# A change to a kernel

A Trainium2 kernel in Tile. Each change is traced through the code before it is run; then its result is given, and at the end why.

## The inputs

From the reference program:

~~~python
D_MODEL = 1024
BATCH = 1
SEQ = 256
DEPTH = 2
D_MIX = D_MODEL
EPS = 1e-6
D_A = D_MIX // 2
HD_A = 64
H_A = D_A // HD_A
DILATED_CFGS = ((128, 1), (512, 4), (2048, 16))
Q_BLOCK = 128
NUM_BUCKETS = 32
REL_MAX_DIST = 1024
D_B = D_MIX // 4
HD_B = 64
H_B = D_B // HD_B
MLSTM_CHUNK = 64
D_C = D_MIX - D_A - D_B
HD_C = 64
H_C = D_C // HD_C
GDN_CHUNK = 64
CONV_W = 5
_SIZES = (D_A, D_A, D_A, D_A,
          D_B, D_B, D_B, 4 * H_B, D_B, D_B,
          3 * D_C, 4 * H_C, D_C)
N_IN = sum(_SIZES)
kernel_name = 'hybrid_dilated_mlstm_gdn_encoder'
_drawn_inputs = setup_inputs
def setup_inputs(seed: int = 0) -> dict:
    key = jax.random.key(seed)
    ks = jax.random.split(key, 14)
    nrm = jax.random.normal
    x = nrm(ks[0], (BATCH, SEQ, D_MODEL), jnp.float32)
    norm_w = 1.0 + 0.02 * nrm(ks[1], (DEPTH, D_MODEL), jnp.float32)
    w_in = nrm(ks[2], (DEPTH, D_MODEL, N_IN), jnp.float32) * D_MODEL ** -0.5
    w_out = nrm(ks[3], (DEPTH, D_MIX, D_MODEL), jnp.float32) * D_MIX ** -0.5
    qk_norm_w = 1.0 + 0.02 * nrm(ks[4], (DEPTH, 2, HD_A), jnp.float32)
    rel_bias = 0.1 * nrm(ks[5], (NUM_BUCKETS, H_A), jnp.float32)
    mlstm_i_bias = 0.1 * nrm(ks[6], (DEPTH, 2, H_B), jnp.float32)
    mlstm_f_bias = 3.0 + 3.0 * jax.random.uniform(ks[7], (DEPTH, 2, H_B), jnp.float32)
    mlstm_norm_w = 1.0 + 0.02 * nrm(ks[8], (DEPTH, HD_B), jnp.float32)
    gdn_conv_w = nrm(ks[9], (DEPTH, CONV_W, 3 * D_C), jnp.float32) * CONV_W ** -0.5
    gdn_a_log = jnp.log(jax.random.uniform(ks[10], (DEPTH, 2, H_C), jnp.float32, 1.0, 16.0))
    dt = jnp.exp(jax.random.uniform(ks[11], (DEPTH, 2, H_C), jnp.float32, np.log(1e-3), np.log(1e-1)))
    gdn_dt_bias = dt + jnp.log(-jnp.expm1(-dt))
    gdn_norm_w = 1.0 + 0.02 * nrm(ks[12], (DEPTH, HD_C), jnp.float32)
    return {'x': x, 'norm_w': norm_w, 'w_in': w_in, 'w_out': w_out, 'qk_norm_w': qk_norm_w,
            'rel_bias': rel_bias, 'mlstm_i_bias': mlstm_i_bias, 'mlstm_f_bias': mlstm_f_bias,
            'mlstm_norm_w': mlstm_norm_w, 'gdn_conv_w': gdn_conv_w, 'gdn_a_log': gdn_a_log,
            'gdn_dt_bias': gdn_dt_bias, 'gdn_norm_w': gdn_norm_w}
def setup_inputs(seed=0):
    import zlib
    import numpy as np
    out = dict(_drawn_inputs(seed))
    spreads = {}
    factors = {'qk_norm_w': 8.0,
     'rel_bias': 6.601,
     'mlstm_i_bias': 8.0,
     'mlstm_norm_w': 6.281,
     'gdn_norm_w': 7.025}
    for name, (base, spread) in spreads.items():
        noise = np.random.default_rng([zlib.crc32(name.encode()), seed]).standard_normal(out[name].shape)
        drawn = base * np.exp(spread * noise) if base else spread * noise
        out[name] = __import__('jax').numpy.asarray(drawn.astype(out[name].dtype))
    for name, factor in factors.items():
        out[name] = (out[name] * factor).astype(out[name].dtype)
    return out
~~~

## The kernel

This version passes the check below.

~~~python
import numpy as np
from contextlib import ExitStack
import concourse.bass as bass
import concourse.tile as tile
from concourse import mybir
from concourse._compat import with_exitstack
F32 = mybir.dt.float32
F32R = mybir.dt.float32r
AF = mybir.ActivationFunctionType
OP = mybir.AluOpType
AX = mybir.AxisListType
DEPTH, S, DM, NCHUNK = 2, 256, 1024, 17
EPS = 1e-6
NEG = -3.0e38
V_LO = 3
WR, WL, WH = 3, 3, 3
WARM = 4
CHUNK_COLS = [3344, 3600, 3856, 1536, 1792, 2832, 3088, 4128,
              2048, 2304, 2560, 0, 256, 512, 768, 1024, 1280]
C_QKV, A_Z, B_O, B_Z, C_Z, B_Q, B_K, B_V, A_Q, A_K, A_V = 0, 3, 5, 6, 7, 8, 9, 10, 11, 13, 15
@with_exitstack
def hybrid_encoder(ctx: ExitStack, tc: tile.TileContext, I, out, dbg=None):
    nc = tc.nc
    V, A, G, T = nc.vector, nc.scalar, nc.gpsimd, nc.tensor
    pool = lambda name, bufs=1, **kw: ctx.enter_context(tc.tile_pool(name=name, bufs=bufs, **kw))
    cp = pool("consts")
    wp = pool("weights", 3)
    sb = pool("work")
    dp = pool("scratch", 1, space=bass.MemoryType.DRAM)
    pj = pool("proj", 2, space=bass.MemoryType.PSUM)
    pm = pool("mix", 4, space=bass.MemoryType.PSUM)
    pc = pool("chain", 2, space=bass.MemoryType.PSUM)
    def proj_ps(name):
        return pj.tile([128, 512], F32, tag="pj", name=name)
    def mix_ps(name):
        return pm.tile([128, 512], F32, tag="mx", name=name)
    def chain_ps(name):
        return pc.tile([128, 512], F32, tag="cx", name=name)
    LN, SI, SG = "natural_log_exp_and_others", "silu_and_others", "sigmoid_and_others"
    PHASES = (LN, SI, LN, SI, SG, LN)
    P_NORM, P_CONV, P_DECAY, P_Z, P_O, P_HEAD = range(6)
    phases = {}
    def act(phase, out, in_, func, **kw):
        k = (st["l"], phase)
        if k not in phases:
            phases[k] = [A.preload_act_table_set(PHASES[phase])], []
        ins = A.activation(out, in_, func, **kw)
        phases[k][1].append(ins)
        return ins
    def const(name, shape):
        t = cp.tile(shape, F32, name=name)
        nc.sync.dma_start(t, I[name])
        return t
    nw = const("nw", [128, DEPTH, 8])
    WGs = cp.tile([128, DEPTH, 8, 64], F32R, name="WGs")
    WGh = WGs[:, :, :, 0:32]
    WG = sb.tile([128, DEPTH, 8, 32], F32, tag="yb", name="WG")
    nc.sync.dma_start(WG, I["WG"])
    xT = sb.tile([128, 8, S], F32, name="xT")
    for i in range(4):
        nc.sync.dma_start(xT[:, 2 * i:2 * i + 2], I["xT"][:, 2 * i:2 * i + 2])
    ones = cp.tile([128, 1], F32, name="ones")
    V.memset(ones, 1.0)
    A.activation(WGh, WG, AF.Copy)
    V.tensor_tensor(WGs[:, :, :, 32:64], WG, WGh.bitcast(F32), op=OP.subtract)
    gt = cp.tile([128, 2, 2, 64], F32, name="gt")
    G.memset(gt, 0.0)
    zero = cp.tile([64, 1], F32, name="zero")
    G.memset(zero, 0.0)
    Tt = cp.tile([128, 2, 8, 64], F32, name="Tt")
    G.memset(Tt, 0.0)
    vb = cp.tile([128, 2, 4, 65], F32, name="vb")
    st = {"l": 0, "n": 0}
    def split_chunk(src, name, n):
        lo = wp.tile([128, 4, n], F32R, tag="wl", bufs=WL, name=f"wl{name}")
        hi = wp.tile([128, 4, n], F32R, tag="wh", bufs=WH, name=f"wh{name}")
        raw = wp.tile([128, 4, n], F32, tag="wr", bufs=WR, name=f"wr{name}")
        nc.sync.dma_start(raw, src)
        A.activation(hi, raw, AF.Copy)
        st["n"] += 1
        (V if st["n"] % V_LO == 0 else G).tensor_tensor(lo, raw, hi.bitcast(F32), op=OP.subtract)
        return hi, lo
    def project(src, name, n, out, nm, by_token, xh, xl, halves=(0, 1)):
        for i, q in enumerate(halves):
            hi, lo = split_chunk(src[:, 4 * q:4 * q + 4], f"{name}_{q}", n)
            for m in range(nm):
                ps = out[:, 256 * m:256 * m + 256]
                s = slice(128 * m, 128 * m + 128)
                for k in range(4):
                    f, e = i + m + k == 0, i == 1 and m == nm - 1 and k == 3
                    x0, x1 = xh(4 * q + k), xl(4 * q + k)
                    if by_token:
                        ops = ((x0[:, s], hi[:, k]), (x1[:, s], hi[:, k]), (x0[:, s], lo[:, k]))
                    else:
                        ops = ((hi[:, k, s], x0), (hi[:, k, s], x1), (lo[:, k, s], x0))
                    for j, (a, b) in enumerate(ops):
                        T.matmul(ps, a, b, start=f and j == 0, stop=e and j == 2, skip_group_check=True)
    def newton(r, v, tmp):
        V.tensor_tensor(tmp, r, r, op=OP.mult)
        V.scalar_tensor_tensor(tmp, tmp, -0.5, v, op0=OP.mult, op1=OP.mult)
        V.scalar_tensor_tensor(r, tmp, 1.5, r, op0=OP.add, op1=OP.mult)
    def rsqrt(phase, r, v, tmp):
        act(phase, r, v, AF.Ln)
        act(phase, r, r, AF.Exp, scale=-0.5)
        newton(r, v, tmp)
    def dump(name, ap):
        if dbg and name in dbg:
            nc.sync.dma_start(dbg[name], ap)
    xh = sb.tile([128, 8, S], F32R, name="xh")
    xl = sb.tile([128, 8, S], F32R, name="xl")
    def x_split(l, kt):
        if kt == 0:
            st["gq"] = mix_ps(f"gq{l}")
        ps = st["gq"]
        sq = sb.tile([128, S], F32, tag="xsq", bufs=2, name=f"xsq{l}_{kt}")
        A.activation(xh[:, kt], xT[:, kt], AF.Copy, scale=nw[:, l, kt:kt + 1])
        V.scalar_tensor_tensor(xl[:, kt], xT[:, kt], nw[:, l, kt:kt + 1], xh[:, kt].bitcast(F32),
                               op0=OP.mult, op1=OP.subtract)
        G.tensor_tensor(sq, xT[:, kt], xT[:, kt], op=OP.mult)
        for j, b in enumerate((xh, xl)):
            T.matmul(ps[0:64, :S], WGs[:, l, kt], b[:, kt], start=kt + j == 0, stop=kt + j == 8,
                     skip_group_check=True)
        T.matmul(ps[64:65, :S], ones, sq, start=kt == 0, stop=kt == 7, skip_group_check=True)
    warm = sb.tile([128, 512], F32, tag="yc", name="warm")
    G.memset(warm, 0.0)
    wps = proj_ps("warm_ps")
    for i in range(WARM):
        T.matmul(wps, warm[:, 0:128], warm, start=True, stop=True)
    for kt in range(8):
        x_split(0, kt)
    ident = const("ident", [128, 128])
    gb = const("gb", [128, DEPTH, 2, 32])
    sgn = const("sgn", [128, 32])
    sel = const("sel", [65, 33])
    cw = const("cw", [128, DEPTH, 6, 5])
    ind = const("ind", [128, 2])
    qkw = const("qkw", [128, DEPTH, 2])
    wq = cp.tile([128, DEPTH], F32, name="wq")
    V.scalar_tensor_tensor(wq, qkw[:, :, 0], 0.125, qkw[:, :, 1], op0=OP.mult, op1=OP.mult)
    late = {}
    for l in range(DEPTH):
        st["l"] = l
        qal, kal = (sb.tile([128, 4, S], F32R, tag=t, name=f"{n}{l}") for t, n in (("yh2", "qal"), ("yl2", "kal")))
        gr = sb.tile([65, S], F32, tag="mm", name=f"gr{l}")
        A.copy(gr, st["gq"][0:65, :S])
        gq = chain_ps(f"gqT{l}")[:, 0:80].rearrange("p (t c) -> p t c", t=2)
        for t in range(2):
            T.matmul(gq[:, t, 0:33], gr[:, 128 * t:128 * t + 128], sel, start=True, stop=True)
        v = sb.tile([128, 2], F32, tag="v2", name=f"v{l}")
        tmp = sb.tile([128, 2], F32, tag="t2", name=f"tmp{l}")
        rc = sb.tile([128, 2], F32, tag="rc", name=f"rc{l}")
        V.tensor_scalar(v, gq[:, :, 32], 1.0 / DM, EPS, op0=OP.mult, op1=OP.add)
        rsqrt(P_NORM, rc, v, tmp)
        rcx = sb.tile([128, 2, 128], F32, tag="hs", name=f"rcx{l}")
        V.tensor_copy(rcx, rc[:, :, None].to_broadcast([128, 2, 128]))
        rb_ps = chain_ps(f"rbp{l}")[:, :S]
        for t in range(2):
            T.matmul(rb_ps[:, 128 * t:128 * t + 128], rcx[:, t], ident, start=True, stop=True)
        rb = sb.tile([128, S], F32, name=f"rb{l}", tag="rb")
        A.copy(rb, rb_ps)
        dump(f"rb{l}", rb)
        def proj(c, fin, by_token):
            ps = proj_ps(f"p{l}_{c}")
            project(I["W"][l, c], f"{l}_{c}", 256, ps, 2, by_token, lambda k: xh[:, k], lambda k: xl[:, k])
            fin(ps.rearrange("p (m t) -> p m t", m=2))
        rb2 = rb[:, None, :].to_broadcast([128, 2, S])
        projT = lambda c, fin: proj(c, fin, False)
        projM = lambda c, fin: proj(c, fin, True)
        gy = sb.tile([128, 2, 32], F32, tag="gy", name=f"gy{l}")
        sp = sb.tile([128, 2, 32], F32, tag="sp", name=f"sp{l}")
        ec = sb.tile([128, 16], F32, tag="ec", name=f"ec{l}")
        act(P_NORM, ec, gb[:, l, 1, 0:16], AF.Exp)
        for t in range(2):
            V.scalar_tensor_tensor(gy[:, t], gq[:, t, 0:32], rc[:, t:t + 1], gb[:, l, 0],
                                   op0=OP.mult, op1=OP.add)
        V.tensor_tensor(gy, gy, sgn[:, None, :].to_broadcast([128, 2, 32]), op=OP.mult)
        act(P_NORM, sp, gy, AF.Abs)
        act(P_NORM, sp, sp, AF.Exp, scale=-1.0)
        act(P_NORM, sp, sp, AF.Ln, bias=1.0)
        V.scalar_tensor_tensor(sp, gy, 0.0, sp, op0=OP.max, op1=OP.add)
        gtv = gt.rearrange("p t w (d c) -> p w t d c", d=2)
        by_dir = lambda x, a: x[:, :, a:a + 16].rearrange("p t (d c) -> p t d c", d=2)
        V.scalar_tensor_tensor(sp[:, :, 0:16], sp[:, :, 0:16], -1.0,
                               ec[:, None, :].to_broadcast([128, 2, 16]), op0=OP.mult, op1=OP.mult)
        V.tensor_copy(gtv[:, 0, :, :, 0:8], by_dir(sp, 0))
        V.tensor_scalar(gtv[:, 1, :, :, 4:8], by_dir(sp, 16)[:, :, :, 4:8], -1.0, None, op0=OP.mult)
        V.tensor_copy(gtv[:, 1, :, :, 0:4], by_dir(gy, 16)[:, :, :, 0:4])
        ps = chain_ps(f"gt{l}")
        for w in range(2):
            for t in range(2):
                c0 = 256 * w + 128 * t
                T.transpose(ps[0:64, c0:c0 + 128], gt[:, t, w], ident)
        lg, dd = ps[0:64, 0:256], ps[0:64, 256:512]
        cum = sb.tile([64, S], F32, tag="cum", name=f"cum{l}")
        mm = sb.tile([64, S], F32, tag="mm", name=f"mm{l}")
        rt = sb.tile([128, S], F32, tag="rt", name=f"rt{l}")
        def scan(o, i, op):
            V.tensor_tensor_scan(o[0:32], zero[0:32].to_broadcast([32, S]), i[0:32], 0.0, OP.add, op)
            V.tensor_tensor_scan(o[32:64, ::-1], zero[32:64].to_broadcast([32, S]), i[32:64, ::-1], 0.0, OP.add, op)
        scan(cum, lg, OP.add)
        V.tensor_tensor(rt[0:64], dd, cum, op=OP.subtract)
        scan(mm, rt, OP.max)
        V.tensor_tensor(rt[64:128], mm, cum, op=OP.add)
        rows = dp.tile([16, 2, 128], F32, tag="rows", name=f"rows{l}")
        bcg = sb.tile([128, 8, S], F32, tag="u8a", name=f"bcg{l}")
        bcm = sb.tile([128, 8, S], F32, tag="u8b", name=f"bcm{l}")
        for d in range(2):
            for t in range(2):
                ts = slice(128 * t, 128 * t + 128)
                nc.sync.dma_start(rows[8 + 4 * d:12 + 4 * d, 1 - t], cum[32 * d + 4:32 * d + 8, ts])
        nc.sync.dma_start(bcg, rows[8:16].rearrange("r a b -> (r a b)").partition_broadcast(128))
        for d in range(2):
            for t in range(2):
                ts = slice(128 * t, 128 * t + 128)
                nc.sync.dma_start(rows[4 * d:4 * d + 4, 1 - t], mm[32 * d:32 * d + 4, ts])
        nc.sync.dma_start(bcm, rows[0:8].rearrange("r a b -> (r a b)").partition_broadcast(128))
        ps = chain_ps(f"rt{l}")
        for t in range(2):
            T.transpose(ps[:, 128 * t:128 * t + 128], rt[:, 128 * t:128 * t + 128], ident)
        col = sb.tile([128, 2, 128], F32, tag="col", name=f"col{l}")
        A.copy(col, ps[:, 0:256].rearrange("p (t c) -> p t c", t=2))
        dump(f"rt{l}", rt)
        cv = sb.tile([128, 4, S], F32, tag="cv", name=f"cv{l}")
        cin = sb.tile([128, 4, S + 4], F32, tag="x6", name=f"cin{l}")
        def conv(c, src, dst):
            G.memset(src[:, :, 0:2], 0.0)
            G.memset(src[:, :, S + 2:S + 4], 0.0)
            def fin(ps):
                V.tensor_tensor(src[:, :, 2:S + 2], ps, rb2, op=OP.mult)
                for j in range(5):
                    for m in range(2):
                        w = cw[:, l, 2 * c + m, j:j + 1]
                        if j == 0:
                            V.tensor_scalar(dst[:, m], src[:, m, 0:S], w, None, op0=OP.mult)
                        else:
                            V.scalar_tensor_tensor(dst[:, m], src[:, m, j:j + S], w, dst[:, m],
                                                   op0=OP.mult, op1=OP.add)
            projT(C_QKV + c, fin)
        for c in range(2):
            ch = cv[:, 2 * c:2 * c + 2]
            conv(c, cin[:, 2 * c:2 * c + 2], ch)
            act(P_CONV, ch, ch, AF.Silu)
        ss = chain_ps(f"ssc{l}")[:, 0:16].rearrange("p (t h) -> p t h", t=2)
        for c in range(2):
            sq = sb.tile([128, 2, S], F32, tag="sq2", bufs=2, name=f"csq{l}_{c}")
            act(P_DECAY, sq, cv[:, 2 * c:2 * c + 2], AF.Square)
            for m in range(2):
                for t in range(2):
                    T.matmul(ss[:, t, 4 * c + 2 * m:4 * c + 2 * m + 2], sq[:, m, 128 * t:128 * t + 128], ind,
                             start=True, stop=True)
        cs = sb.tile([128, 4, 2, 8], F32, tag="cs", name=f"cs{l}")
        vn, r2, r1, t8 = (cs[:, i] for i in range(4))
        V.tensor_scalar(vn, ss, EPS, None, op0=OP.add)
        V.reciprocal(r2, vn)
        rsqrt(P_DECAY, r1, vn, t8)
        V.tensor_scalar(r1[:, :, 0:4], r1[:, :, 0:4], 0.125, None, op0=OP.mult)
        V.tensor_tensor(r1[:, :, 4:8], r1[:, :, 4:8], vn[:, :, 4:8], op=OP.mult)
        V.tensor_scalar(r2[:, :, 0:4], r2[:, :, 0:4], 1.0 / 4096, None, op0=OP.mult)
        def decay(ph, e, d, r, cidx, sub):
            b = (bcm if sub else bcg)[:, r]
            for o, i, t in (((0, 256), (0, 256), 0), ((256, 384), (0, 128), 1)) if d == 0 else \
                    (((0, 128), (128, 256), 0), ((128, 384), (0, 256), 1)):
                V.tensor_scalar(e[:, o[0]:o[1]], b[:, i[0]:i[1]], col[:, t, cidx:cidx + 1], 0.0,
                                op0=OP.subtract if sub else OP.add, op1=OP.max if sub else OP.min)
            act(ph, e, e, AF.Exp, scale=-1.0 if sub else 1.0)
            dg = e[:, 128:384] if d == 0 else e[:, 0:256]
            sg = 1 if d == 0 else -1
            G.affine_select(dg, dg, [[0, 2], [sg, 128]], OP.is_ge, 0.0, base=0, channel_multiplier=-sg)
        def products(o, a, b, cols):
            for i, (x, y) in enumerate(((0, 0), (1, 0), (0, 1))):
                T.matmul(o, a[x][:, cols], b[y], start=i == 0, stop=i == 2)
        def gram(ks, qs, ps):
            rev = [q.rearrange("p (t c) -> p t c", t=2)[:, ::-1] for q in qs]
            for s in range(2):
                products(ps[:, 256 * s:256 * s + 256].rearrange("p (t c) -> p t c", t=2), ks, rev,
                         slice(128 * s, 128 * s + 128))
            return ps
        ch_, cl_ = (sb.tile([128, 4, S], F32R, tag=t, name=f"{n}{l}") for t, n in (("W", "cvh"), ("zbc", "cvl")))
        for c in (1, 0):
            cs_ = slice(2 * c, 2 * c + 2)
            A.activation(ch_[:, cs_], cv[:, cs_], AF.Copy)
            V.tensor_tensor(cl_[:, cs_], cv[:, cs_], ch_[:, cs_].bitcast(F32), op=OP.subtract)
        Mt = sb.tile([128, 8, 384], F32, tag="Mt", name=f"Mt{l}")
        At = sb.tile([128, 8, 384], F32, tag="At", name=f"At{l}")
        for h in range(4):
            for d in range(2):
                decay(P_DECAY, At[:, 4 * d + h], d, 4 * d + h, 32 * d + 4 + h, False)
        for h in range(4):
            hp = slice(64 * (h % 2), 64 * (h % 2) + 64)
            q, k = ([x[hp, m] for x in (ch_, cl_)] for m in (h // 2, 2 + h // 2))
            kk = gram(k, k, chain_ps(f"kk{l}_{h}"))
            qk = gram(k, q, chain_ps(f"qk{l}_{h}"))
            for d in range(2):
                n = 4 * d + h
                for s, a, b in ((0, 0, 256), (1, 256, 384)) if d == 0 else ((0, 0, 128), (1, 128, 384)):
                    w, r = slice(128 * d + a, 128 * d + b), r2[:, s, 4 + h:5 + h]
                    e = At[:, n, a:b]
                    V.scalar_tensor_tensor(Mt[:, n, a:b], kk[:, w], r, e, op0=OP.mult, op1=OP.mult)
                    V.scalar_tensor_tensor(e, qk[:, w], r, e, op0=OP.mult, op1=OP.mult)
        dump(f"Mt{l}", Mt)
        dump(f"At{l}", At)
        cn = sb.tile([128, 4, 2, 32], F32, tag="l1", name=f"cn{l}")
        xd = dp.tile([4, 16, 32, 32], F32, tag="xd", name=f"xd{l}")
        yd = dp.tile([2, 4, 16, 32, 16], F32, tag="yd", name=f"yd{l}")
        for g in range(4):
            gs = slice(32 * g, 32 * g + 32)
            V.transpose(cn[gs], Mt[gs, 0:4, 128:384].rearrange("p h (t c) -> p h t c", t=2)[:, :, :, gs])
            nc.sync.dma_start(xd[g, 0:8].rearrange("b r c -> r b c"), cn[gs].rearrange("p h t c -> p (h t) c"))
            for t in range(2):
                nc.sync.dma_start(xd[g, 8 + t:16:2].rearrange("b r c -> r b c"),
                                  Mt[gs, 4:8, 128 * t + 32 * g:128 * t + 32 * g + 32])
        X = sb.tile([128, 32, 32], F32, tag="x6", name=f"X{l}")
        Y = sb.tile([128, 32, 16], F32, tag="y4", name=f"Y{l}")
        lt = sb.tile([128, 16 * 16], F32, tag="l1", name=f"lt{l}")
        for p in range(2):
            nc.sync.dma_start(X[64 * p:64 * p + 64], xd.rearrange("g b r c -> (g b) r c"))
        G.memset(Y, 0.0)
        for p in range(2):
            G.memset(Y[64 * p:64 * p + 64].rearrange("p r c -> p (r c)")[:, 16 * p:512:33], 1.0)
        for j in range(31):
            a, b = 31 - j, j // 2 + 1
            t = lt[:, :a * b].rearrange("p (a b) -> p a b", b=b)
            V.tensor_tensor(t, X[:, j + 1:32, j:j + 1].to_broadcast([128, a, b]),
                            Y[:, j:j + 1, 0:b].to_broadcast([128, a, b]), op=OP.mult)
            V.tensor_tensor(Y[:, j + 1:32, 0:b], Y[:, j + 1:32, 0:b], t, op=OP.subtract)
        qka = sb.tile([128, 8, S], F32R, tag="u8a", name=f"qka{l}")
        qa, ka = (qka[:, 0:4], qal), (qka[:, 4:8], kal)
        sma = sb.tile([128, 4, 3, 2, 4], F32, tag="sma", name=f"sma{l}")
        rc64 = sb.tile([128, 2], F32, tag="rc64", name=f"rc64{l}")
        V.scalar_tensor_tensor(rc64, rc, 1.0 / 64, rc, op0=OP.mult, op1=OP.mult)
        by_head = lambda a: a[:, :, None].to_broadcast([128, 2, 4])
        for c in range(4):
            def fin(ps, c=c):
                sq = sb.tile([128, 512], F32, tag="sq2", bufs=2, name=f"asq{l}_{c}")
                A.activation(sq, ps.rearrange("p t d -> p (t d)"), AF.Square)
                v_, r_, t_ = (sma[:, c, i] for i in range(3))
                V.tensor_reduce(v_, sq.rearrange("p (t h d) -> p t h d", t=2, d=64), axis=AX.X, op=OP.add)
                V.tensor_tensor(v_, v_, by_head(rc64), op=OP.mult)
                V.tensor_scalar(v_, v_, EPS, None, op0=OP.add)
                rsqrt(P_DECAY, r_, v_, t_)
                V.tensor_tensor(r_, r_, by_head(rc), op=OP.mult)
                qm = sb.tile([128, 512], F32, tag="qm", bufs=2, name=f"qm{l}_{c}")
                V.tensor_tensor(qm.rearrange("p (g d) -> p g d", d=64), ps.rearrange("p t (h d) -> p (t h) d", d=64),
                                r_.rearrange("p t h -> p (t h)")[:, :, None].to_broadcast([128, 8, 64]), op=OP.mult)
                tp = mix_ps(f"qT{l}_{c}")
                for m in range(2):
                    for t in range(2):
                        T.transpose(tp[:, 256 * m + 128 * t:256 * m + 128 * t + 128],
                                    qm[:, 256 * t + 128 * m:256 * t + 128 * m + 128], ident)
                tv = tp.rearrange("p (m t) -> p m t", m=2)
                hi, lo = (x[:, 2 * (c % 2):2 * (c % 2) + 2] for x in (qa, ka)[c // 2])
                if c < 2:
                    A.activation(hi, tv, AF.Copy, scale=wq[:, l:l + 1])
                    V.scalar_tensor_tensor(lo, tv, wq[:, l:l + 1], hi.bitcast(F32), op0=OP.mult, op1=OP.subtract)
                else:
                    A.activation(hi, tv, AF.Copy)
                    V.tensor_tensor(lo, tv, hi.bitcast(F32), op=OP.subtract)
            projM(A_Q + c, fin)
        if l == 0:
            lnm = const("lnm", [128, 384])
        va = sb.tile([128, 2, 512], F32, tag="va", name=f"vas{l}")
        for c in range(2):
            def fin(ps, c=c):
                for t in range(2):
                    A.activation(va[:, t, 256 * c:256 * c + 256], ps[:, t], AF.Copy, scale=rc[:, t:t + 1])
            projM(A_V + c, fin)
        yr = sb.tile([128, 4, S], F32, tag="yr", name=f"yr{l}")
        sps = {}
        def logits(h):
            hp, m = slice(64 * (h % 2), 64 * (h % 2) + 64), h // 2
            sps[h] = mix_ps(f"as{l}_{h}").rearrange("p (a b) -> p a b", a=2)
            for t in range(2):
                products(sps[h][:, t], [x[hp, m] for x in qa], [x[hp, m] for x in ka], slice(128 * t, 128 * t + 128))
        logits(0)
        logits(1)
        for h in range(8):
            hp, m = slice(64 * (h % 2), 64 * (h % 2) + 64), h // 2
            if h % 2 == 0:
                yp = chain_ps(f"ya{l}_{m}")[:, :S]
            ps = sps[h]
            pt = sb.tile([128, 512], F32, tag="sc", bufs=5, name=f"pt{l}_{h}").rearrange("p (a b) -> p a b", a=2)
            pT = sb.tile([128, 2, S], F32, tag="pT", bufs=2, name=f"pT{l}_{h}")
            th = sb.tile([128, 384], F32, tag="T", bufs=3, name=f"T{l}_{h}")
            nc.sync.dma_start(th, I["relT"][:, h])
            G.tensor_tensor(th, th, lnm, op=OP.add)
            sm = sb.tile([128, 4, 2], F32, tag="sm", bufs=3, name=f"sm{l}_{h}")
            for t in range(2):
                V.tensor_tensor_reduce(pt[:, t], ps[:, t], th[:, 128 * (1 - t):128 * (1 - t) + 256],
                                       1.0, NEG, OP.add, OP.max, sm[:, 0, t:t + 1])
            V.tensor_scalar(sm[:, 1], sm[:, 0], -1.0, None, op0=OP.mult)
            for t in range(2):
                act(P_DECAY, pt[:, t], pt[:, t], AF.Exp, bias=sm[:, 1, t:t + 1], accum_out=sm[:, 2, t:t + 1])
            V.reciprocal(sm[:, 3], sm[:, 2])
            for t in range(2):
                V.tensor_scalar(pt[:, t], pt[:, t], sm[:, 3, t:t + 1], None, op0=OP.mult)
            if h + 2 < 8:
                logits(h + 2)
            ps = mix_ps(f"ap{l}_{h}").rearrange("p (a b) -> p a b", a=2)
            for t in range(2):
                for kt in range(2):
                    T.transpose(ps[:, kt, 128 * t:128 * t + 128], pt[:, t, 128 * kt:128 * kt + 128], ident)
            A.activation(pT, ps, AF.Copy)
            for kt in range(2):
                T.matmul(yp[hp], va[:, kt, 64 * h:64 * h + 64], pT[:, kt], start=kt == 0, stop=kt == 1)
            if h % 2:
                V.tensor_copy(yr[:, m], yp)
        cvv = sb.tile([128, 2, S], F32, tag="cvv", name=f"cvv{l}")
        conv(2, sb.tile([128, 2, S + 4], F32, tag="sq2", bufs=2, name=f"vin{l}"), cvv)
        so = sb.tile([128, 2, 256], F32, tag="so", name=f"so{l}")
        def fin(ps):
            for t in range(2):
                A.activation(so[:, t], ps[:, t], AF.Copy, scale=rc[:, t:t + 1])
        projM(B_O, fin)
        act(P_O, so, so, AF.Sigmoid)
        za = sb.tile([128, 4, S], F32, tag="za", name=f"za{l}")
        for c in range(2):
            def fin(ps, c=c):
                V.tensor_tensor(za[:, 2 * c:2 * c + 2], ps, rb2, op=OP.mult)
            projT(A_Z + c, fin)
        act(P_Z, cvv, cvv, AF.Silu)
        ps = mix_ps(f"vT{l}")
        for t in range(2):
            for m in range(2):
                T.transpose(ps[:, 256 * t + 128 * m:256 * t + 128 * m + 128],
                            cvv[:, m, 128 * t:128 * t + 128], ident)
        vv = sb.tile([128, 2, 256], F32, tag="vv", name=f"vv{l}")
        pv = ps.rearrange("p (t h d) -> p t h d", t=2, d=64)
        vw = vv.rearrange("p t (h d) -> p t h d", d=64)
        for a, b, o, i in ((0, 64, slice(0, 2), slice(0, 2)), (64, 128, 0, 1), (64, 128, 1, 0)):
            V.tensor_tensor(vw[a:b, o], pv[a:b, i],
                            r1[a:b, i, 4:8, None].to_broadcast([64, 2, 4, 64] if a == 0 else [64, 4, 64]), op=OP.mult)
        zbc = sb.tile([128, 2, 2, 256], F32, tag="zbc", name=f"zbc{l}")
        for j, c in ((0, B_Z), (1, C_Z)):
            def fin(ps, j=j):
                for t in range(2):
                    A.activation(zbc[:, j, t], ps[:, t], AF.Copy, scale=rc[:, t:t + 1])
            projM(c, fin)
        act(P_Z, zbc, zbc, AF.Silu)
        act(P_Z, za, za, AF.Silu)
        if l == 0:
            hnw = const("hnw", [128, DEPTH, 2, 64])
        for j in range(2):
            z8 = zbc[:, j].rearrange("p t (h d) -> p (t h) d", d=64)
            G.tensor_tensor(z8, z8, hnw[:, l, j][:, None, :].to_broadcast([128, 8, 64]), op=OP.mult)
        dump(f"za{l}", za)
        nc.sync.dma_start(yd.rearrange("p g b r c -> (p g b) r c"), Y)
        cy = sb.tile([128, 2, 16, 16], F32, tag="x6", name=f"cy{l}")
        cyt = sb.tile([128, 8, 32], F32, tag="rt", name=f"cyt{l}")
        cyv = cy.rearrange("q p b c -> q b c p")
        for g in range(4):
            gs, hs = slice(32 * g, 32 * g + 32), slice(32 * (g % 2), 32 * (g % 2) + 32)
            for p in range(2):
                nc.sync.dma_start(cy[gs, p], yd[p, g].rearrange("b r c -> r b c"))
            V.transpose(Tt[gs, 0, :, hs].rearrange("q b (c p) -> q b c p", p=2), cyv[gs, 0:8])
            A.copy(Tt[gs, 1, :, hs].rearrange("q b (c p) -> q b c p", p=2), cyv[gs, 8:16])
        V.transpose(cyt.rearrange("q b (c p) -> q b c p", p=2), cyv[:, 8:16])
        def off(d, b, h, t):
            if d == 0:
                return Mt[64 * b:64 * b + 32, h, 128 + 128 * t + 64 * b + 32:128 + 128 * t + 64 * b + 64]
            return Mt[64 * b + 32:64 * b + 64, 4 + h, 128 * t + 64 * b:128 * t + 64 * b + 32]
        gp = chain_ps(f"gp{l}")
        for h in range(4):
            for t in range(2):
                n = 2 * h + t
                for b in range(2):
                    u, w = slice(64 * b, 64 * b + 32), slice(64 * b + 32, 64 * b + 64)
                    T.matmul(gp[w, 32 * n:32 * n + 32], off(0, b, h, t), cyv[u, n], start=True, stop=True)
                    T.matmul(gp[u, 32 * n:32 * n + 32], off(1, b, h, t), cyt[w, n], start=True, stop=True)
        gsb = sb.tile([128, 8, 32], F32, tag="l1", name=f"gsb{l}")
        A.copy(gsb, gp[:, 0:256].rearrange("p (n c) -> p n c", n=8))
        gp = chain_ps(f"gp2{l}")
        for n in range(8):
            for b in range(2):
                u, w = slice(64 * b, 64 * b + 32), slice(64 * b + 32, 64 * b + 64)
                T.matmul(gp[u, 32 * n:32 * n + 32], gsb[w, n], Tt[w, 0, n, 32:64], start=True, stop=True)
                T.matmul(gp[w, 32 * n:32 * n + 32], gsb[u, n], Tt[u, 1, n, 0:32], start=True, stop=True)
        gv = gp[:, 0:256].rearrange("p (n c) -> p n c", n=8)
        for b in range(2):
            u, w = slice(64 * b, 64 * b + 32), slice(64 * b + 32, 64 * b + 64)
            A.activation(Tt[u, 0, :, 32:64], gv[u], AF.Copy, scale=-1.0)
            A.activation(Tt[w, 1, :, 0:32], gv[w], AF.Copy, scale=-1.0)
        dump(f"Tt{l}", Tt)
        W = sb.tile([128, 2, 2, 256], F32, tag="W", name=f"W{l}")
        for n in range(4):
            slot = (0, 1, 1, 0)[n]
            blk = (n, 3 - n)
            if n:
                ps = chain_ps(f"sub{l}_{n}")
                for d in range(2):
                    t, b = divmod(blk[d], 2)
                    rows_ = slice(64 * b, 64 * b + 64)
                    full, half = (t == 1, b == 1) if d == 0 else (t == 0, b == 0)
                    for h in range(4):
                        o = ps[rows_, 64 * h:64 * h + 64]
                        hs = slice(64 * h, 64 * h + 64)
                        m = Mt[:, 4 * d + h]
                        if full:
                            base = 0 if d == 0 else 256
                            T.matmul(o, m[:, base + 64 * b:base + 64 * b + 64], W[:, d, 1 - t, hs],
                                     start=True, stop=not half)
                        if half:
                            src = slice(64 * (1 - b), 64 * (1 - b) + 64)
                            base = (128 + 128 * t if d == 0 else 128 * t) + 64 * b
                            T.matmul(o, m[src, base:base + 64], W[src, d, t, hs], start=not full, stop=True)
                R = sb.tile([128, 256], F32, tag="R", bufs=2, name=f"R{l}_{n}")
                V.tensor_tensor(R, vv[:, slot], ps[:, 0:256], op=OP.subtract)
            else:
                R = vv[:, slot]
            ps = chain_ps(f"wn{l}_{n}")
            for d in range(2):
                t, b = divmod(blk[d], 2)
                rows_ = slice(64 * b, 64 * b + 64)
                for h in range(4):
                    hs = slice(64 * h, 64 * h + 64)
                    T.matmul(ps[rows_, hs], Tt[rows_, d, 2 * h + t, :], R[rows_, hs], start=True, stop=True)
            for d in range(2):
                t, b = divmod(blk[d], 2)
                rows_ = slice(64 * b, 64 * b + 64)
                A.copy(W[rows_, d, t], ps[rows_, 0:256])
        oT = chain_ps(f"oc{l}")
        for m in range(2):
            for j in range(2):
                h = 2 * m + j
                for i, (d, s, o, a) in enumerate(((0, 0, 0, 0), (0, 1, 0, 256), (1, 0, 128, 0), (1, 1, 0, 128))):
                    n = 256 if i in (0, 3) else 128
                    T.matmul(oT[64 * j:64 * j + 64, 256 * m + o:256 * m + o + n], W[:, d, s, 64 * h:64 * h + 64],
                             At[:, 4 * d + h, a:a + n], start=m + i == 0, stop=i == 3, skip_group_check=True)
        ops = chain_ps(f"ot{l}")
        for m in range(2):
            os_ = sb.tile([128, S], F32, tag="R", bufs=2, name=f"os{l}_{m}")
            A.copy(os_, oT[:, 256 * m:256 * m + 256])
            for t in range(2):
                T.transpose(ops[:, 256 * t + 128 * m:256 * t + 128 * m + 128], os_[:, 128 - 128 * t:256 - 128 * t],
                            ident)
        yh2, yl2 = (sb.tile([128, 4, S], F32R, tag=t, name=f"{t}{l}") for t in ("yh2", "yl2"))
        def head_norm(name, src, z, y, r1=None, r2=None):
            sq = y
            sm = sb.tile([128, 3, 8], F32, tag="smh" + name, name=f"{name}sm{l}")
            act(P_HEAD, sq, src, AF.Square)
            V.tensor_reduce(sm[:, 0], sq, axis=AX.X, op=OP.add)
            if r1 is None:
                V.tensor_scalar(sm[:, 0], sm[:, 0], 1.0 / 64, EPS, op0=OP.mult, op1=OP.add)
            else:
                s2 = sm[:, 0].rearrange("p (t h) -> p t h", t=2)
                V.tensor_tensor(s2, s2, r2, op=OP.mult)
                V.tensor_scalar(sm[:, 0], sm[:, 0], EPS, None, op0=OP.add)
            rsqrt(P_HEAD, sm[:, 1], sm[:, 0], sm[:, 2])
            if r1 is not None:
                s1 = sm[:, 1].rearrange("p (t h) -> p t h", t=2)
                V.tensor_tensor(s1, s1, r1, op=OP.mult)
            for i in range(8):
                V.scalar_tensor_tensor(y[:, i], src[:, i], sm[:, 1, i:i + 1], z[:, i], op0=OP.mult, op1=OP.mult)
        def to_y(name, y, k0):
            ps = (chain_ps if name == "c" else mix_ps)(f"{name}T{l}")
            for m in range(2):
                for t in range(2):
                    T.transpose(ps[:, 256 * m + 128 * t:256 * m + 128 * t + 128],
                                y[:, 4 * t + 2 * m:4 * t + 2 * m + 2].rearrange("p a d -> p (a d)"), ident)
            pv = ps.rearrange("p (m t) -> p m t", m=2)
            A.activation(yh2[:, k0:k0 + 2], pv, AF.Copy)
            V.tensor_tensor(yl2[:, k0:k0 + 2], pv, yh2[:, k0:k0 + 2].bitcast(F32), op=OP.subtract)
        yc = sb.tile([128, 8, 64], F32, tag="yc", name=f"yc{l}")
        head_norm("c", ops.rearrange("p (g d) -> p g d", d=64),
                  zbc[:, 1].rearrange("p t (h d) -> p (t h) d", d=64), yc, r1[:, :, 0:4], r2[:, :, 0:4])
        to_y("c", yc, 2)
        dump(f"yc{l}", yc)
        bqk = sb.tile([128, 2, 4, S], F32R, tag="u8a", name=f"bqk{l}")
        for i, c in enumerate((B_Q, B_K)):
            def fin(ps, i=i):
                hi, lo = (bqk[:, j, 2 * i:2 * i + 2] for j in range(2))
                A.activation(hi, ps, AF.Copy)
                V.tensor_tensor(lo, ps, hi.bitcast(F32), op=OP.subtract)
            projT(c, fin)
        r8 = sb.tile([128, 3, 2], F32, tag="r8", name=f"r8{l}")
        V.tensor_tensor(r8[:, 0], rc, rc, op=OP.mult)
        V.reciprocal(r8[:, 1], rc)
        V.tensor_scalar(r8[:, 2], r8[:, 1], 8.0, None, op0=OP.mult)
        V.tensor_copy(vb[:, :, :, 64], rc[:, :, None].to_broadcast([128, 2, 4]))
        def fin(ps):
            for t in range(2):
                A.activation(vb[:, t, :, 0:64], ps[:, t].rearrange("p (h d) -> p h d", d=64), AF.Copy,
                             scale=r8[:, 0, t:t + 1])
        projM(B_V, fin)
        em = sb.tile([128, 2, 2, 4], F32, tag="em", name=f"em{l}")
        for d in range(2):
            act(P_HEAD, em[:, d], col[:, :, 64 + 32 * d:68 + 32 * d], AF.Exp, scale=-1.0)
            V.tensor_tensor(em[:, d], em[:, d], r8[:, 2, :, None].to_broadcast([128, 2, 4]), op=OP.mult)
        hb = sb.tile([128, 2, 4, 64], F32, tag="hb", name=f"hb{l}")
        rd = sb.tile([128, 2, 2, 2, 2], F32, tag="rd_", name=f"rd{l}")
        for p in range(2):
            sc = {}
            for j in range(2):
                h = 2 * p + j
                hp = slice(64 * j, 64 * j + 64)
                ps = gram(*([bqk[hp, x, m] for x in range(2)] for m in (2 + p, p)), mix_ps(f"bs{l}_{h}"))
                for d in range(2):
                    s_ = sb.tile([128, 512], F32, tag="sc", bufs=5, name=f"sc{l}_{d}{h}")[:, 0:384]
                    decay(P_HEAD, s_, d, 4 * d + h, 32 * d + h, True)
                    V.tensor_tensor(s_, ps[:, 128 * d:128 * d + 384], s_, op=OP.mult)
                    sc[d, j] = s_
            for d in range(2):
                ps = mix_ps(f"bn{l}_{p}{d}")
                for t in range(2):
                    terms = (((0, 1),), ((0, 0), (1, 2)))[t] if d == 0 else (((0, 0), (1, 2)), ((1, 1),))[t]
                    for j in range(2):
                        c0 = 65 * (2 * t + j)
                        for i, (s, blkc) in enumerate(terms):
                            T.matmul(ps[:, c0:c0 + 65], sc[d, j][:, 128 * blkc:128 * blkc + 128],
                                     vb[:, s, 2 * p + j], start=i == 0, stop=i == len(terms) - 1)
                nd = ps[:, 0:260].rearrange("p (t h e) -> p t h e", t=2, e=65)
                r_ = rd[:, p, d]
                A.activation(r_, nd[:, :, :, 64], AF.Abs)
                V.tensor_tensor(r_, r_, em[:, d, :, 2 * p:2 * p + 2], op=OP.max)
                V.reciprocal(r_, r_)
                rb_ = r_[:, :, :, None].to_broadcast([128, 2, 2, 64])
                o = hb[:, :, 2 * p:2 * p + 2]
                if d == 0:
                    V.tensor_tensor(o, nd[:, :, :, 0:64], rb_, op=OP.mult)
                else:
                    t_ = sb.tile([128, 2, 2, 64], F32, tag="hs", name=f"hs{l}_{p}")
                    V.tensor_tensor(t_, nd[:, :, :, 0:64], rb_, op=OP.mult)
                    V.tensor_tensor(o, o, t_, op=OP.add)
        V.tensor_tensor(hb, hb, so.rearrange("p t (h d) -> p t h d", d=64), op=OP.mult)
        yb = sb.tile([128, 8, 64], F32, tag="yb", name=f"yb{l}")
        head_norm("b", hb.rearrange("p t h d -> p (t h) d"),
                  zbc[:, 0].rearrange("p t (h d) -> p (t h) d", d=64), yb)
        to_y("b", yb, 0)
        dump(f"yb{l}", yb)
        yh = sb.tile([128, 4, S], F32R, tag="cv", name=f"yh{l}")
        yl = sb.tile([128, 4, S], F32R, tag="x6", name=f"yl{l}")
        for m in range(0, 4, 2):
            ms = slice(m, m + 2)
            V.tensor_tensor(yr[:, ms], yr[:, ms], za[:, ms], op=OP.mult)
            A.activation(yh[:, ms], yr[:, ms], AF.Copy)
            V.tensor_tensor(yl[:, ms], yr[:, ms], yh[:, ms].bitcast(F32), op=OP.subtract)
            dump(f"ya{l}_{m}", yr[:, ms])
        po = [(proj_ps if c < 2 else mix_ps)(f"po{l}_{c}") for c in range(4)]
        parts = [(lambda k: (yh[:, k], yl[:, k]), 4, (c,)) for c in range(4)]
        parts += [(lambda k, b=b: (yh2[:, 2 * b + k], yl2[:, 2 * b + k]), 2, (2 * j, 2 * j + 1))
                  for b in range(2) for j in range(2)]
        order_ = (4, 5, 0, 1, 2, 3, 6, 7)
        for i in order_:
            y, nk, cs = parts[i]
            hi, lo = split_chunk(I["WO"][l, i], f"o{l}_{i}", 256)
            hi, lo = (x.rearrange("p a b -> p (a b)").rearrange("p (k c) -> p k c", k=nk) for x in (hi, lo))
            for n, c in enumerate(cs):
                for m in range(2):
                    ps = po[c][:, 256 * m:256 * m + 256]
                    s = slice(256 * n + 128 * m, 256 * n + 128 * m + 128)
                    for k in range(nk):
                        x0, x1 = y(k)
                        f = i in order_[:2] and m + k == 0
                        e = i in order_[-2:] and m == 1 and k == nk - 1
                        for j, (a, b) in enumerate(((hi[:, k, s], x0), (hi[:, k, s], x1), (lo[:, k, s], x0))):
                            T.matmul(ps, a, b, start=f and j == 0, stop=e and j == 2, skip_group_check=True)
                    if i in order_[-2:]:
                        kt = 2 * c + m
                        V.tensor_tensor(xT[:, kt], xT[:, kt], ps, op=OP.add)
                        if l + 1 < DEPTH:
                            x_split(l + 1, kt)
                if i in order_[-2:] and l + 1 == DEPTH:
                    nc.sync.dma_start(out[:, 2 * c:2 * c + 2], xT[:, 2 * c:2 * c + 2])
    order = [g for k in sorted(phases) for g in phases[k]]
    for a, b in zip(order, order[1:]):
        for j in b:
            for i in a:
                tc.add_manual_dep(getattr(j, "ins", j), getattr(i, "ins", i).name,
                                  mybir.DependencyInfo(mybir.DependencyClass.NoSync, mybir.DependencyReason.DATA),
                                  reason="activation tables in phases")
def _bucket(rel):
    n = np.abs(rel)
    large = 8 + (np.log(np.maximum(n, 1) / 8) / np.log(1024 / 8) * 8).astype(np.int32)
    return (rel > 0).astype(np.int32) * 16 + np.where(n < 8, n, np.minimum(large, 15))
def _layout(x, norm_w, w_in, w_out, qk_norm_w, rel_bias, mlstm_i_bias, mlstm_f_bias, mlstm_norm_w,
            gdn_conv_w, gdn_a_log, gdn_dt_bias, gdn_norm_w):
    f = np.float32
    c = np.ascontiguousarray
    o = {}
    o["xT"] = c(x[0].T.reshape(8, 128, S).transpose(1, 0, 2))
    o["nw"] = c(norm_w.reshape(DEPTH, 8, 128).transpose(2, 0, 1))
    o["cw"] = c(gdn_conv_w.reshape(DEPTH, 5, 6, 128).transpose(3, 0, 2, 1))
    o["qkw"] = c(np.concatenate([qk_norm_w, qk_norm_w], -1).transpose(2, 0, 1))
    o["hnw"] = c(np.broadcast_to(np.stack([mlstm_norm_w, gdn_norm_w], 1), (128, DEPTH, 2, 64)))
    W = np.empty((DEPTH, NCHUNK, 128, 8, 256), f)
    for i, k in enumerate(CHUNK_COLS):
        W[:, i] = w_in[:, :, k:k + 256].reshape(DEPTH, 8, 128, 256).transpose(0, 2, 1, 3)
    wo = w_out.reshape(DEPTH, 8, 128, DM).transpose(0, 2, 1, 3)
    WO = [wo[:, :, 0:4, 256 * i:256 * i + 256] for i in range(4)]
    WO += [wo[:, :, k:k + 2, j:j + 512] for k in (4, 6) for j in (0, 512)]
    o["WO"] = np.stack([x.reshape(DEPTH, 128, 4, 256) for x in WO], 1)
    o["W"] = W
    WG = np.empty((128, DEPTH, 8, 32), f)
    gb = np.zeros((128, DEPTH, 2, 32), f)
    gs = np.ones((128, 32), f)
    for d in range(2):
        for r, base, bias in ((8 * d, 2816 + 8 + 4 * d, mlstm_f_bias), (8 * d + 4, 4112 + 4 * d, gdn_dt_bias),
                              (16 + 8 * d, 2816 + 4 * d, mlstm_i_bias), (20 + 8 * d, 4112 + 8 + 4 * d, None)):
            WG[:, :, :, r:r + 4] = w_in[:, :, base:base + 4].reshape(DEPTH, 8, 128, 4).transpose(2, 0, 1, 3)
            if bias is not None:
                gb[:, :, 0, r:r + 4] = bias[:, d]
        gb[:, :, 1, 8 * d + 4:8 * d + 8] = gdn_a_log[:, d]
        gs[:, 8 * d:8 * d + 4] = -1
        gs[:, 20 + 8 * d:24 + 8 * d] = -1
    o["WG"], o["gb"], o["sgn"] = WG, gb, gs
    o["ident"] = np.eye(128, dtype=f)
    half = (np.arange(128) // 64)
    o["ind"] = (half[:, None] == np.arange(2)).astype(f)
    o["sel"] = np.zeros((65, 33), f)
    o["sel"][np.arange(65), np.append(np.tile(np.arange(32), 2), 32)] = 1
    off = np.arange(384)[None, :] - 128 - np.arange(128)[:, None]
    o["relT"] = c(rel_bias[_bucket(off)].transpose(0, 2, 1))
    m = ((np.abs(off) <= 64).astype(int) + ((off % 4 == 0) & (np.abs(off) <= 256))
         + ((off % 16 == 0) & (np.abs(off) <= 1024)))
    o["lnm"] = np.where(m > 0, np.log(np.maximum(m, 1)), -1e30).astype(f)
    return o
def build(nc, arrays, dbg=None):
    I = {k: nc.dram_tensor("in_" + k, a.shape, mybir.dt.from_np(a.dtype), kind="ExternalInput").ap()
         for k, a in arrays.items()}
    out = nc.dram_tensor("out_0", (128, 8, S), F32, kind="ExternalOutput").ap()
    D = {k: nc.dram_tensor("dbg_" + k, s, F32, kind="ExternalOutput").ap() for k, s in (dbg or {}).items()}
    with tile.TileContext(nc, schedule_with_timeline_sim=True) as tc:
        hybrid_encoder(tc, I, out, D)
def kernel(**inputs):
    import concourse.bacc as bacc
    from concourse.bass_utils import run_bass_kernel_spmd
    arrays = _layout(**{k: np.asarray(v) for k, v in inputs.items()})
    nc = bacc.Bacc("TRN2", target_bir_lowering=False, num_devices=1)
    build(nc, arrays)
    r = run_bass_kernel_spmd(nc, [{"in_" + k: a for k, a in arrays.items()}], core_ids=[0])
    y = r.results[0]["out_0"]
    return np.ascontiguousarray(y.transpose(1, 0, 2).reshape(DM, S).T)[None]
~~~

## The check

Each version is built for the chip and then run in the instruction-level simulator with its race detector on. The run must end, and the outputs must be finite and agree with the reference within bounds. A version can fail by a data race, a semaphore race, a deadlock, NaN or inf, wrong values, a read of memory that it has not written, or a refusal by the build. The simulator fills memory that was never written with NaN and refuses most reads of bytes that still belong to an earlier tile. Tile gives a tile its slot at its first write; tiles of one tag take their slots in the order in which the code first writes them, while other ready work may be reordered; a deadlock over slots is found when the kernel is built.

## Change 1, to the kernel above

~~~diff
--- before.py
+++ after.py
@@ -260,9 +260,8 @@
             b = (bcm if sub else bcg)[:, r]
             for o, i, t in (((0, 256), (0, 256), 0), ((256, 384), (0, 128), 1)) if d == 0 else \
                     (((0, 128), (128, 256), 0), ((128, 384), (0, 256), 1)):
-                V.tensor_scalar(e[:, o[0]:o[1]], b[:, i[0]:i[1]], col[:, t, cidx:cidx + 1], 0.0,
-                                op0=OP.subtract if sub else OP.add, op1=OP.max if sub else OP.min)
-            act(ph, e, e, AF.Exp, scale=-1.0 if sub else 1.0)
+                act(ph, e[:, o[0]:o[1]], b[:, i[0]:i[1]], AF.Exp, scale=-1.0 if sub else 1.0,
+                    bias=col[:, t, cidx:cidx + 1])
             dg = e[:, 128:384] if d == 0 else e[:, 0:256]
             sg = 1 if d == 0 else -1
             G.affine_select(dg, dg, [[0, 2], [sg, 128]], OP.is_ge, 0.0, base=0, channel_multiplier=-sg)
~~~

### Trace

1. The diff, in order.
   - The `V.tensor_scalar` pair in `decay` goes. It had written `min(b + col, 0)` or `max(b - col, 0)` into `e`.
   - The whole-tile in-place `act(ph, e, e, AF.Exp, ...)` goes. Two `act` calls replace it, reading `b` (`bcg` or `bcm`, tags u8a and u8b) with `bias=col[:, t, cidx:cidx + 1]` and writing slices of `e` (`At[:, n]` or an "sc" tile). No PSUM bank, tag or shape changes.

2. Is the sign right? ScalarE computes func(scale * in + bias). With `sub` False that is exp(b + col); with `sub` True it is exp(-b + col), equal to exp(-(b - col)). Both match the old argument apart from the clamp.

3. Are the operands legal? `b` is [128,256] or [128,128] fp32 in SBUF, and the bias is a [128,1] SBUF column. The Trainium skill's "ScalarE: Activation LUTs" allows a [128,1] pointer bias. The output slices have the same widths.

4. Is every byte of `e` written before it is read? For d=0 the writes are 0:256 and 256:384; for d=1 they are 0:128 and 128:384. Both cover 384 columns. `bcg`, `bcm` and `col` are filled earlier by DMAs and `A.copy(col, ...)`, and Tile tracks those reads from ACT.

5. Can slots or phases now form a cycle? The first writer of `e` becomes a phase-ordered ACT instruction. `At` is first written in P_DECAY, where its Exp already stood, and its previous user is layer 0's `oT`, which leads into P_HEAD of layer 0, an earlier phase. "sc" has 5 slots: eight `pt` tiles, then eight `s_` tiles. The `pt` Exp is in P_DECAY and the `s_` Exp in P_HEAD, so both orders agree. The old Exp already waited for the removed VectorE writes, so moving the first write to ACT adds no backward edge. Both phases use set LN, which has Exp.

6. What did the clamp do for retained elements? `rows[..., 1 - t]` swaps the tiles, so b[0:128] is query tile 1 and b[128:256] is query tile 0. For d=0, e[0:128] is query 1 with key 0, wholly causal, and 128:384 holds the two diagonal blocks that `affine_select` masks. Retained GDN arguments are cum_q - cum_k + log beta, at most 0 up to rounding. Retained mLSTM arguments are rt_k - mm_q, at most 0 because `mm` is a running maximum. The clamp is idle there, so retained values agree up to rounding.

7. What about the other triangle, before the mask? For d=0, query 0 and key 127, the GDN argument is minus the sum of log decays over 127 steps, plus log beta. It is positive. The old `OP.min` with 0.0 capped it, giving exp at most 1. Now it goes into Exp uncapped.

8. How large is it? The decay per step is exp(a_log) * softplus(gate + dt_bias), with exp(a_log) uniform in 1..16, softplus(dt_bias) log-uniform in 0.001..0.1, and a gate of standard deviation about 1. The mean softplus is about 1.6 dt. With factor 12 and dt 0.06 the sum is 127 * 12 * 0.096, about 146. fp32 Exp overflows near 88.7. The threshold is factor * dt above about 0.43, met by roughly 13% of head draws. Two layers, two directions and four heads give 16 draws, so at least one overflows with probability near 0.9. log beta takes off only a few units.

9. Does mLSTM overflow too? Its forget bias is 3 to 6, so the log forget is about -0.07 or smaller in size per step, under 10 across 127 steps. The input gate, with its bias raised eightfold, adds a few units. That Exp stays finite.

10. Is the infinity removed? `G.affine_select(dg, dg, ..., 0.0, ...)` comes after the Exp and fills the acausal entries with 0.0. As a selection it leaves finite numbers for `Mt`, `At` and the output; as a multiplication it would make NaN. The Trainium skill does not say which. Either way ACT has written inf into `At` and GpSimd reads it. The check covers inf on the way as well as in the output, and this inf lies on the way.

11. Weighing: races, space, phase order and retained values close. What remains is exp of a large positive acausal argument in the GDN decay, very likely for these gate distributions and present before the mask on every schedule. The forecast is a failure by inf at the Exp into `At`. The doubt is whether a masked inf counts and whether the drawn gates reach 88.

Verdict before the run: it produces NaN or inf (chance of passing: 27 in 100).

### Result

The version produced NaN or inf.

~~~text
NonfiniteError: dt.float32@bcg0_232_set+1408:[[2048, 128], [1, 128]]_acted has 2260 nonfinite elements, 13.7939453125%
~~~

## Trying a fix

Steps 7, 8 and 10 found this fault. Offset 1408 is 5 * 256 + 128, so bcg row 5 (d=1, h=1), columns 128:256, a diagonal block; 2260 of its 16384 results overflowed. The acausal entries need masking before Exp; masking there keeps the fused bias and frees VectorE.

~~~diff
--- before.py
+++ after.py
@@ -259,11 +259,14 @@
         def decay(ph, e, d, r, cidx, sub):
             b = (bcm if sub else bcg)[:, r]
-            for o, i, t in (((0, 256), (0, 256), 0), ((256, 384), (0, 128), 1)) if d == 0 else \
-                    (((0, 128), (128, 256), 0), ((128, 384), (0, 256), 1)):
-                act(ph, e[:, o[0]:o[1]], b[:, i[0]:i[1]], AF.Exp, scale=-1.0 if sub else 1.0,
-                    bias=col[:, t, cidx:cidx + 1])
-            dg = e[:, 128:384] if d == 0 else e[:, 0:256]
             sg = 1 if d == 0 else -1
-            G.affine_select(dg, dg, [[0, 2], [sg, 128]], OP.is_ge, 0.0, base=0, channel_multiplier=-sg)
+            sc_ = -1.0 if sub else 1.0
+            for t in range(2):
+                a = 128 * (1 - d) + 128 * t
+                dg = e[:, a:a + 128]
+                G.affine_select(dg, b[:, 128 * (1 - t):128 * (1 - t) + 128], [[sg, 128]], OP.is_ge, -1e30 * sc_,
+                                base=0, channel_multiplier=-sg)
+                act(ph, dg, dg, AF.Exp, scale=sc_, bias=col[:, t, cidx:cidx + 1])
+            act(ph, e[:, 256 * d:256 * d + 128], b[:, 128 * d:128 * d + 128], AF.Exp, scale=sc_,
+                bias=col[:, d, cidx:cidx + 1])
         def products(o, a, b, cols):
             for i, (x, y) in enumerate(((0, 0), (1, 0), (0, 1))):
~~~

Each acausal entry now reaches Exp as -1e30 plus a bias of ordinary size and becomes 0, as the masked attention logits with -1e30 already do. Retained arguments are at most 0 up to rounding, and the three blocks cover all 384 columns. New risks are GpSimd as first writer of At and sc tiles, and a one-dimensional select pattern. The order of first writes is unchanged, so a pass is likely. Chance of passing: 86 in 100.

The patched version passed the check.

The run confirms that masking before Exp leaves finite, agreeing outputs; the patched version was not run on a chip. It cures the fault and keeps the fused bias, but gives up one Exp over both query tiles of a key. "need masking before Exp" is too strong: the old cap would serve too. "first writer of At and sc tiles" holds for `At` and for the `s_` tiles, but not for the `pt` tiles of tag "sc", which VectorE still writes first. The mLSTM half gets the same mask, though no message shows an overflow there.

## Why change 1 failed

Under this check, the argument of an Exp must stay below overflow, near 88.7 in fp32, for every element it computes, including those a later mask discards. A large negative argument is harmless, since it gives 0. The rule comes from the message, which names the activation's own result. Before the change, `op1=OP.max if sub else OP.min` against 0.0 protected these lines. Harm on a chip is unclear and not run: if the later mask selects, the inf is discarded; if it multiplies, NaN follows.

The trace in hindsight. The forecast was right. Steps 7 and 8 decided it, and both hold: the missing cap on acausal arguments, then their size against 88.7. The 13 percent share and the 0.9 chance over 16 draws hold as estimates. The result settles both doubts of step 11: the drawn gates reach overflow, already in layer 0, and an inf that a later mask may remove still counts. Step 10 left the late mask's action open; neither run settles it, since the patched version masks before the Exp. The chance of passing, 27, remained rather high against odds of overflow of 0.9.

To carry over. When a clamp before an Exp is folded away, bound the argument from above over every element computed, including those a later mask discards, because this check inspects the activation's own output.
